# A change to a kernel

A Trainium2 kernel in raw Bass. Each change is traced through the code before it is run; then its result is given, and at the end why.

## The inputs

From the reference program:

~~~python
D_MODEL = 1024
BATCH = 1
SEQ = 256
DEPTH = 2
N_HEADS_ATTN = 8
HEAD_DIM = 64
N_KV_GROUPS = 2
HEADS_PER_GROUP = N_HEADS_ATTN // N_KV_GROUPS
D_ATTN = N_HEADS_ATTN * HEAD_DIM
D_KV = N_KV_GROUPS * HEAD_DIM
D_CONV = D_MODEL - D_ATTN
CONV_WIDTH = 3
CMP_BLOCK = 32
CMP_STRIDE = 16
CMP_OVERLAP = CMP_BLOCK // CMP_STRIDE
CMP_HIDDEN = 256
SEL_BLOCK = 64
SEL_RATIO = SEL_BLOCK // CMP_STRIDE
N_SELECT = 16
WINDOW = 512
Q_BLOCK = 128
ROPE_THETA = 500000.0
ROPE_DIM = HEAD_DIM // 4
D_FF = 2816
N_GATES = 3 * N_HEADS_ATTN
D_IN_PROJ = D_ATTN + 6 * D_KV + N_GATES + 3 * D_CONV
EPS = 1e-6
NEG_INF = -1e30
FORCE_SCORE = 1e9
MAX_POS_OFFSET = 1024
SCALE = 1.0 / math.sqrt(HEAD_DIM)
DEPTH_2 = 1
GRID_W = 64
CTX_LEN = 256
N_MOD = 6
F_GROUPS = 8
F_GROUP_DIM = 128
F_WIDTH = F_GROUPS * F_GROUP_DIM
D_INNER = 2 * D_MODEL
N_HEADS = D_INNER // HEAD_DIM
N_GROUPS = 4
HEADS_PER_GROUP_2 = N_HEADS // N_GROUPS
D_STATE = 128
BC_WIDTH = N_GROUPS * D_STATE
CONV_K = 5
CHUNK = 128
def setup_inputs(seed=0):
    out = dict(first_inputs(seed))
    for name, value in second_inputs(seed + 1).items():
        if name != "x":
            out[name + "_2"] = value
    return out
def setup_inputs(seed=0):
    import zlib
    import numpy as np
    out = dict(_drawn_inputs(seed))
    spreads = {}
    factors = {'cmp_pe_k': 8.0,
     'cmp_pe_v': 3.398,
     'ctx_2': 8.0,
     'c_ctx_2': 6.061,
     'b_mod_2': 3.707,
     'norm1_w_2': 7.136,
     'norm2_w_2': 3.548,
     'conv_b_2': 8.0,
     'd_skip_2': 64.0,
     'ssd_norm_w_2': 8.0,
     'b_router_2': 8.0,
     'b_gate_up_2': 8.0,
     'b_down_2': 42.027}
    for name, (base, spread) in spreads.items():
        noise = np.random.default_rng([zlib.crc32(name.encode()), seed]).standard_normal(out[name].shape)
        drawn = base * np.exp(spread * noise) if base else spread * noise
        out[name] = __import__('jax').numpy.asarray(drawn.astype(out[name].dtype))
    for name, factor in factors.items():
        out[name] = (out[name] * factor).astype(out[name].dtype)
    return out
~~~

## The kernel

This version passes the check below. Parts that the changes do not touch are left out, as marked.

~~~python
import numpy as np
import concourse.bass as bass
from concourse import mybir
F32 = mybir.dt.float32
F32R = mybir.dt.float32r
I32 = mybir.dt.int32
U32 = mybir.dt.uint32
ALU = mybir.AluOpType
ACT = mybir.ActivationFunctionType
AX = mybir.AxisListType
P = 128
SEQ = 256
MT = SEQ // P
D = 1024
KD = D // P
# ... lines 16 to 18 left out
CHUNK = 4096
RING = 3
HALF = CHUNK // 2
N_HI = 4
H, DK, G = 8, 64, 2
D_FF = 2816
N_GU = D_FF // 512
FF_TAIL = D_FF - 512 * N_GU
KF = D_FF // P
N_DOWN = -(-KF // 4)
# ... lines 29 to 32 left out
ROPE_HALF = 8
Z_COLS = 1304
assert FF_TAIL == 256 and KF == 22
# ... lines 36 to 38 left out
NH2, HD2, NG2, NSTATE = 32, 64, 4, 128
BC = NG2 * NSTATE
OFF_BF, OFF_BB, OFF_DT = 2048, 2560, 3072
# ... lines 42 to 47 stand in the diff
    "mixer_dve": "angle rotated dup u xb cmp_hidT cmp_vb cmp_s cmp_step cmp_sub cmp_p conv att_step mod_copied mod_added att_sum cmp_added u_scaled o_scaled",
    "mixer_pe": "cmp_turned cmp_kv cmp_scores cmp_p_turned cmp_o mod_turned xc_first bg_first",
    "mixer_act": "rope cmp_hid gates cmp_exp cmp_pT cmp_o_out kT kc2 qT",
    "second_dve": "mod_T tap cx_lo dt xw_c xw h1 h_decayed decay yo y_sum y z_mul AB_even uT_lo y_lo hx_lo g0 gated mix mix_lo o_gained",
# ... lines 52 to 57 left out
}.items() for name in names.split()}
# ... lines 59 to 67 left out
    def up(self, name, *key):
        step = 16 if name.startswith("dma_") else 1
        sem = self.sem(name)
        count = self.n[SHARED.get(name, name)] = self.n[SHARED.get(name, name)] + step
        if key:
            assert (name, key) not in self.marks, (name, key)
            self.marks[name, key] = count
        return sem, step
    def at(self, name, *key, back=0):
        sem, n = self.sem(name), self.known.get((name, key), 1)
        return sem, self.value(name, n, back)
# ... lines 79 to 99 left out
def view(t, off, *dims):
    n = int(np.prod(dims))
    a = t[:, off:off + n]
    if len(dims) == 1:
        return a
    names = "abcd"[:len(dims)]
    return a.rearrange(f"p ({' '.join(names)}) -> p {' '.join(names)}", **dict(zip(names, dims)))
# ... lines 107 to 129 left out
def constants_2():
# ... lines 131 to 138 left out
    c["slot"] = np.tile(i[None, :], (P, 1))
# ... lines 140 to 150 left out
    at, off = {}, 0
    for k, v in c.items():
        at[k] = (off, v.shape[1])
        off += v.shape[1]
    return at, np.concatenate([v.astype(np.float32) for v in c.values()], axis=1)
# ... lines 156 to 170 left out
class Half:
    def __init__(self, h, k, width, chunk, j):
        self.h, self.buf, self.k, self.width, self.chunk, self.j = h, h % N_HI, k, width, chunk, j
# ... lines 174 to 179 stand in the diff
        self.s = Signals(nc, known)
        self.stat = self.sb("stat", [P, 64])
        self.rope = self.sb("rope", [P, 2, MT, ROPE_HALF])
        ring_f, ring_r = self.both("ring", RING * CHUNK)
        self.ring = [ring_f[:, i * CHUNK:(i + 1) * CHUNK] for i in range(RING)]
        self.ring_lo = [ring_r[:, i * CHUNK:(i + 1) * CHUNK] for i in range(RING)]
        self.split_f, split_r = self.both("split", N_HI * HALF)
        self.split = [split_r[:, i * HALF:(i + 1) * HALF] for i in range(N_HI)]
        self.bank = [nc.alloc_psum_tensor(f"bank{i}", [P, 512], F32) for i in range(8)]
        self.x = self.sb("x", [P, MT, D])
        self.xf, self.xr = self.both("xT", 2 * KD * SEQ)
        self.xT = [view(self.xr, j * KD * SEQ, KD, SEQ) for j in range(2)]
# ... lines 192 to 194 left out
        self.cols = self.sb("cols", [P, D])
# ... lines 196 to 206 left out
        at = self.nc.sbuf_base
# ... lines 208 to 213 left out
    def plan_stream(self):
        t = self.t
        self.chunks, self.halves, self.in_slot, self.used, self.n_slots = [], [], [None] * RING, {}, RING
        n_ffn = 2 * N_GU + 1 + N_DOWN
        for layer in range(DEPTH):
            for part in range(3):
                if part == 1:
                    self.plan_mixer(t["stream1"][layer, n_ffn:n_ffn + 10], t["stream2"][6 * layer:6 * layer + 6])
                    continue
                at = 0 if part == 0 else n_ffn + 10
                for c in range(2 * N_GU + 1):
                    self.add_chunk(t["stream1"][layer, at + c], KD, 512, True)
                for c in range(N_DOWN):
                    n = min(4, KF - 4 * c)
# ... lines 228 to 238 stand in the diff
            self.add_chunk(t["stream2"][c], 4, D, True)
        self.raw = [chunk for chunk in self.chunks if not chunk.halves]
        self.pe_raw = self.pe_half = self.act_half = self.dve_half = 0
    def plan_mixer(self, own, mod):
        for c, w in enumerate((512, 512, Z_COLS - 1024, 512, 512)):
            self.add_chunk(own[c, :, 0:KD * w], KD, w, True)
        for c in range(2):
            self.add_chunk(own[6 + c], 16, CMP_HIDDEN, False)
        self.add_chunk(own[5], KD, 512, True)
        for c in range(6):
            self.add_chunk(mod[c], KD, 512, False)
            if c == 3:
                u_part = self.add_chunk(own[9], 4, D, True)
                self.used[u_part.c] = u_part.c + 2.5
        self.add_chunk(own[8], 4, D, True)
    def add_chunk(self, src, kt, width, split, by_column=False):
        slot = min(range(self.n_slots), key=lambda i: self.used[self.in_slot[i].c] if self.in_slot[i] else i - RING)
        chunk = self.in_slot[slot] = Chunk(len(self.chunks), src, kt, width, slot, self.in_slot[slot])
        self.used[chunk.c] = chunk.c
        self.chunks.append(chunk)
        if split:
            n = 2 if kt * width > HALF else 1
            for j in range(n):
                half = Half(len(self.halves), kt if by_column else kt // n, width // n if by_column else width, chunk, j)
                chunk.halves.append(half)
                self.halves.append(half)
        return chunk
    def sp_stream(self):
        sp, up = self.nc.sync, self.s.up
# ... lines 268 to 276 stand in the diff
                n = half.k * half.width
                if half.h:
                    sp.dma_start(self.ring[ch.slot][:, half.j * HALF:half.j * HALF + n],
                                 ch.src[:, half.j * n:(half.j + 1) * n]).then_inc(*up(f"dma_ring{ch.slot}_{half.j}", ch.c))
    def free_at(self, chunk, j):
        return self.s.at("half_used", chunk.halves[min(j, len(chunk.halves) - 1)].h) if chunk.halves else self.raw_at(chunk.c)
    def raw_at(self, c):
        return self.s.at("raw_used", c)
    def raw_up(self, c):
        return self.s.up("raw_used", c)
    def part(self, half, ring):
        return ring[half.chunk.slot][:, half.j * HALF:half.j * HALF + half.k * half.width]
    def act_split(self, n=1):
        act, at, up = self.nc.scalar, self.s.at, self.s.up
        for half in self.halves[self.act_half:self.act_half + n]:
            if half.h == 0:
                act.wait_ge(*at("dma_first_half", 0))
            else:
                act.wait_ge(*at(f"dma_ring{half.chunk.slot}_{half.j}", half.chunk.c))
            if half.h >= N_HI:
                act.wait_ge(*at("half_used", half.h - N_HI))
            hi = self.split[half.buf][:, 0:half.k * half.width]
            act.copy(hi, self.part(half, self.ring)).then_inc(*up("half_hi", half.h))
# ... lines 300 to 311 stand in the diff
        if wait:
            self.pe_wait_half(half)
# ... lines 314 to 326 stand in the diff
        return mm
    def pe_wide(self, actT, banks, freed, turned=None):
        pe, at, up = self.nc.tensor, self.s.at, self.s.up
        k0 = 0
        while k0 < KD:
            half, w = self.pe_take()
            for m in range(MT):
# ... lines 334 to 337 left out
                for k in range(half.k):
                    mm = self.matmul3(self.bank[banks[m]][:, 0:half.width], actT,
                                      (slice(None), k0 + k, slice(m * P, (m + 1) * P)), w, (slice(None), k),
# ... lines 341 to 345 left out
        pe, at, up = self.nc.tensor, self.s.at, self.s.up
# ... lines 347 to 367 left out
    def pe_deep(self, actT, kt, part_ready, st, between, inside=None):
        pe, at, up = self.nc.tensor, self.s.at, self.s.up
# ... lines 370 to 385 left out
        self.mm = self.matmul3(self.bank[2 * m + h][:, :], actT, (slice(None), k_at, slice(m * P, (m + 1) * P)),
                               w, (slice(None), k, slice(h * 512, (h + 1) * 512)), k_at == k_first, k_at == k_last)
    def pe_last(self, actT, k0, st, part_ready, inside=None):
        pe, at, up = self.nc.tensor, self.s.at, self.s.up
        parts = [self.pe_take(wait=False) for j in range(2)]
        a, b = self.tiles
        if self.next is None:
# ... lines 393 to 395 left out
        for i, (j, k, m) in enumerate(order):
# ... lines 397 to 400 left out
                pe.wait_ge(*at(*part_ready(m, k0 + 2 * j + k)))
            for h in range(2):
                self.pe_deep_part(actT, k0 + 2 * j + k, None, m, h, w, k, k0 + 3)
# ... lines 404 to 410 stand in the diff
            elif j not in [o[0] for o in order[i + 1:]]:
                mm.then_inc(*up("half_used", half.h))
        return "half_used", half.h
    def act_rstd(self, st, src, width, col):
        act, at, up = self.nc.scalar, self.s.at, self.s.up
        for m in range(MT):
            if m:
                act.wait_ge(*at("sum_sq", st, m - 1))
            act.activation(self.squares[:, 0:width], src[:, m, :], ACT.Square, scale=width ** -0.5,
                           accum_out=self.stat[:, col + m:col + m + 1]).then_inc(*up("sum_sq", st, m))
    def pool_rstd(self, st, col):
        pool, at, up = self.nc.gpsimd, self.s.at, self.s.up
        s = self.stat[:, col:col + MT]
        pool.wait_ge(*at("sum_sq", st, MT - 1))
        pool.tensor_scalar(s, s, EPS, None, ALU.add).then_inc(*up("mean_sq", st))
        pool.wait_ge(*at("mean_sq", st))
        pool.tensor_tensor(s, s, self.stat[:, 62:62 + MT], ALU.pow).then_inc(*up("rstd", st))
    def pool_rstd_of(self, st, col, m):
        pool, at, up = self.nc.gpsimd, self.s.at, self.s.up
# ... lines 430 to 435 left out
        act, at, up = self.nc.scalar, self.s.at, self.s.up
# ... lines 437 to 440 left out
        dve, at, up = self.nc.vector, self.s.at, self.s.up
# ... lines 442 to 444 left out
    def pe_turn(self, st, src, kt, waits):
        pe, at, up = self.nc.tensor, self.s.at, self.s.up
# ... lines 447 to 458 left out
        act, at, up = self.nc.scalar, self.s.at, self.s.up
# ... lines 460 to 470 left out
    def dve_turn_lo(self, st, gain, dst, kt):
        dve, at, up = self.nc.vector, self.s.at, self.s.up
        for q in range(kt // 2):
            b = 4 + q % 4
            dve.wait_ge(*at("turn_hi", st, q))
            if gain is None:
                both = self.bank[b][:, :].rearrange("p (k n) -> p k n", k=2)
                dve.tensor_tensor(dst[1][:, 2 * q:2 * q + 2, :], both, dst[0][:, 2 * q:2 * q + 2, :].bitcast(F32),
                                  ALU.subtract).then_inc(*up("turn_lo", st, q))
# ... lines 480 to 486 left out
        pe, at, up = self.nc.tensor, self.s.at, self.s.up
# ... lines 488 to 493 left out
        act, at, up = self.nc.scalar, self.s.at, self.s.up
# ... lines 495 to 499 left out
    def dve_turn_x(self, st, gain, m, h):
        dve, at, up = self.nc.vector, self.s.at, self.s.up
        dve.wait_ge(*at("turn_hi", st, m, h))
        for k in range(4):
            to = (slice(None), 4 * h + k, slice(m * P, (m + 1) * P))
# ... lines 505 to 509 left out
        act, at, up = self.nc.scalar, self.s.at, self.s.up
# ... lines 511 to 522 left out
        pool, at, up = self.nc.gpsimd, self.s.at, self.s.up
# ... lines 524 to 529 left out
    def dve_joint(self, st):
        dve, at, up = self.nc.vector, self.s.at, self.s.up
        dve.wait_ge(*at("dma_row", st))
        for m in self.tiles:
            for h in range(2):
                cols = slice(h * 512, (h + 1) * 512)
                dve.wait_ge(*at("post_sq", st, m, h))
                dve.tensor_tensor(self.hout[:, m, cols], self.bank[2 * m + h][:, :], self.row[:, cols],
                                  ALU.mult).then_inc(*up("hout", st, m, h))
            dve.wait_ge(*at("post_rstd", st, m))
            for h in range(2):
                cols = slice(h * 512, (h + 1) * 512)
                dve.wait_ge(*at("hout", st, m, h))
# ... lines 543 to 553 left out
        self.hout = view(self.work, off + 4096, MT, D)
# ... lines 555 to 561 left out
        at = self.layer * N_LAYER_COLS + LAYER_COLS[name][0]
        return self.cols[:, at:at + 8]
    def pool_ffn(self, st, before, post_row):
        if before:
            self.nc.gpsimd.wait_ge(*self.s.at("x_new", before, self.tiles_in[1], 1))
# ... lines 567 to 572 left out
        pe, at, up = self.nc.tensor, self.s.at, self.s.up
# ... lines 574 to 609 left out
    def act_ffn(self, st):
        act, at, up = self.nc.scalar, self.s.at, self.s.up
# ... lines 612 to 628 left out
        for i in range(N_GU + 1):
            width = 512 if i < N_GU else FF_TAIL
# ... lines 631 to 642 left out
            self.act_split(1 if i < N_GU else 2)
            if i == 1 and not self.before:
# ... lines 645 to 652 left out
                self.act_scaled("ctx", self.ctx, self.ctx, 2)
        hidden_hi(N_GU, FF_TAIL)
        if self.last_ffn:
# ... lines 656 to 662 stand in the diff
    def dve_ffn(self, st):
        dve, at, up = self.nc.vector, self.s.at, self.s.up
        if not self.before:
            self.dve_split(1)
            dve.wait_ge(*at("dma_first", 0))
            dve.wait_ge(*at("dma_cols", 0))
            for h in range(2):
                if h:
                    self.dve_split(1)
                for m in range(MT):
                    self.dve_turn_x(st, self.gain, m, h)
        self.dve_split(2)
        if not self.before:
            self.dve_rope()
        def hidden_lo(i, width):
            for j2 in range(0, width // P, 2):
# ... lines 679 to 681 left out
                dve.tensor_tensor(lo, self.bank[6 + q % 2][:, :].rearrange("p (a b) -> p a b", a=2), hi.bitcast(F32),
                                  ALU.subtract).then_inc(*up("hT_lo", st, q))
        for i in range(N_GU + 1):
            width = 512 if i < N_GU else FF_TAIL
# ... lines 686 to 690 left out
            for m in range(MT):
                up_part = (self.bank[self.up_banks(i)[m]][:, :] if i < N_GU
                           else self.bank[self.gate_banks(i)[m]][:, width:2 * width])
                dve.wait_ge(*at("silu", st, i, m))
                dve.scalar_tensor_tensor(self.hid[i % 2][:, m, 0:width], up_part, self.stat[:, m:m + 1],
                                         self.sig[i % 2][:, m, 0:width], ALU.mult, ALU.mult).then_inc(*up("hid", st, i, m))
            if i:
                hidden_lo(i - 1, 512)
            self.dve_split(1 if i < N_GU else 2)
# ... lines 700 to 702 left out
                self.dve_scaled("ctx", self.ctx, self.ctx, 2)
        hidden_lo(N_GU, FF_TAIL)
        if self.last_ffn:
# ... lines 706 to 713 stand in the diff
    def ffn(self, st, before, pre, post_row, following):
        self.ffn_views()
        self.st, self.last_ffn = st, following is None
        self.before, self.gain, self.next = before, self.gain_of(pre), following
        self.tiles_in, self.tiles = (1, 0) if before and before[0] == "m" else (0, 1), (0, 1)
        self.gate_done, self.up_done = [None] * (N_GU + 1), [None] * (N_GU + 1)
        self.pool_ffn(st, before, post_row)
# ... lines 721 to 724 left out
        act, at, up = self.nc.scalar, self.s.at, self.s.up
# ... lines 726 to 737 left out
        dve, at, up, last = self.nc.vector, self.s.at, self.s.up, self.s.last
# ... lines 739 to 769 left out
    def dve_rotate(self, dst, src, m, nh, tmp, key):
        dve, up, last = self.nc.vector, self.s.up, self.s.last
        cos, sin = (spread(self.rope[:, i, m, :], 1, nh) for i in range(2))
        x1, x2 = src[:, :, 0:ROPE_HALF], src[:, :, ROPE_HALF:2 * ROPE_HALF]
# ... lines 774 to 777 left out
        dve.tensor_tensor(dst[:, :, 0:ROPE_HALF], t[0], t[1], ALU.subtract).then_inc(*up("rotated"))
# ... lines 779 to 781 left out
        at = [0]
# ... lines 783 to 805 left out
        at[0] = scratch
# ... lines 807 to 809 left out
        self.hout = view(self.work, 1024, MT, D)
# ... lines 811 to 815 left out
    def pool_mixer(self, st, before, post_row, conv_row):
        pool, at, up = self.nc.gpsimd, self.s.at, self.s.up
        pool.wait_ge(*at("x_new", before, 1, 1))
# ... lines 819 to 839 left out
        for i, src in enumerate(srcs):
# ... lines 841 to 844 left out
        pe, at, up, bank = self.nc.tensor, self.s.at, self.s.up, self.bank
# ... lines 846 to 862 left out
        pe, at, up, bank = self.nc.tensor, self.s.at, self.s.up, self.bank
        b, m, g = self.units[i]
        pe.wait_ge(*at("p", st, i))
        for half in range(2):
# ... lines 867 to 876 left out
        pe, at, up = self.nc.tensor, self.s.at, self.s.up
# ... lines 878 to 889 left out
        pe, at, up, bank, ident = self.nc.tensor, self.s.at, self.s.up, self.bank, self.ident
# ... lines 891 to 944 left out
        pe, at, up = self.nc.tensor, self.s.at, self.s.up
# ... lines 946 to 948 left out
        for j, (half, w) in enumerate(self.bg_parts):
# ... lines 950 to 958 left out
        pe, up = self.nc.tensor, self.s.up
# ... lines 960 to 966 left out
        pe, at = self.nc.tensor, self.s.at
# ... lines 968 to 972 left out
        pe, at, up = self.nc.tensor, self.s.at, self.s.up
# ... lines 974 to 982 left out
        pe, at, up = self.nc.tensor, self.s.at, self.s.up
        pe.wait_ge(*at("p", st, 7))
        pe.wait_ge(*at("turn_lo", (st, "u"), 1))
        half, w = self.pe_take()
# ... lines 987 to 994 left out
    def pe_compress(self, st):
        pe, at, up, bank = self.nc.tensor, self.s.at, self.s.up, self.bank
        pe.wait_ge(*at("xb", st))
        pe.wait_ge(*at("kc2", st, 0))
        chunks = [self.pe_take_raw() for kv in range(2)]
        for j in range(16):
            for kv in range(2):
                ch, w = chunks[kv]
                mm = pe.matmul(bank[6][32 * kv:32 * kv + 32, 0:CMP_HIDDEN],
                               self.xb[kv][:, j].rearrange("p a b -> p (a b)"), w[:, j, :], start=(j == 0), stop=(j == 15))
                if j == 15:
                    mm.then_inc(*self.raw_up(ch.c))
        self.cmp_chunk = [ch.c for ch, w in chunks]
    def pe_compressed_turn(self, st):
        pe, at, up = self.nc.tensor, self.s.at, self.s.up
# ... lines 1010 to 1016 left out
        pe, at, up, bank = self.nc.tensor, self.s.at, self.s.up, self.bank
# ... lines 1018 to 1027 left out
        pe, at, up, bank = self.nc.tensor, self.s.at, self.s.up, self.bank
# ... lines 1029 to 1039 left out
        pe, at, up = self.nc.tensor, self.s.at, self.s.up
# ... lines 1041 to 1047 left out
        pe, at, up = self.nc.tensor, self.s.at, self.s.up
# ... lines 1049 to 1052 left out
    def pe_mod(self, st, n):
        pe, at, up, bank = self.nc.tensor, self.s.at, self.s.up, self.bank
        c = self.mod_at + n
        ch, w = self.pe_take_raw()
# ... lines 1057 to 1065 left out
        mm.then_inc(*self.raw_up(ch.c))
        self.mod_chunk[c] = ch.c
    def pe_mod_turn(self, st, n):
        pe, at, up, bank = self.nc.tensor, self.s.at, self.s.up, self.bank
# ... lines 1070 to 1073 left out
        elif n in (3, 4):
# ... lines 1075 to 1079 left out
    def dve_mod(self, n):
        dve, at, up = self.nc.vector, self.s.at, self.s.up
        c = self.mod_at + n
        dve.wait_ge(*self.raw_at(self.mod_chunk[c]))
# ... lines 1084 to 1087 left out
        dve, at, up = self.nc.vector, self.s.at, self.s.up
# ... lines 1089 to 1095 left out
        act, at, up = self.nc.scalar, self.s.at, self.s.up
# ... lines 1097 to 1109 left out
        act, up = self.nc.scalar, self.s.up
# ... lines 1111 to 1113 left out
        act, at = self.nc.scalar, self.s.at
# ... lines 1115 to 1120 left out
        act, at, up = self.nc.scalar, self.s.at, self.s.up
# ... lines 1122 to 1125 left out
    def act_mixer(self, st):
        act, at, up, bank = self.nc.scalar, self.s.at, self.s.up, self.bank
# ... lines 1128 to 1154 left out
        act.wait_ge(*self.raw_at(self.cmp_chunk[0]))
        act.wait_ge(*self.raw_at(self.cmp_chunk[1]))
# ... lines 1157 to 1194 left out
        act, at, up = self.nc.scalar, self.s.at, self.s.up
# ... lines 1196 to 1200 left out
        act, at, up = self.nc.scalar, self.s.at, self.s.up
# ... lines 1202 to 1207 left out
    def dve_turn_o(self, st, m):
        dve, at, up = self.nc.vector, self.s.at, self.s.up
        dve.wait_ge(*at("turn_hi", (st, "o"), m))
        for k in range(4):
            to = (slice(None), k, slice(m * P, (m + 1) * P))
# ... lines 1213 to 1216 left out
        dve, at, up = self.nc.vector, self.s.at, self.s.up
# ... lines 1218 to 1221 left out
        act, at, up = self.nc.scalar, self.s.at, self.s.up
# ... lines 1223 to 1231 left out
        dve, at, up = self.nc.vector, self.s.at, self.s.up
# ... lines 1233 to 1241 left out
        dve, at, up = self.nc.vector, self.s.at, self.s.up
# ... lines 1243 to 1251 left out
        dve, at, up, last = self.nc.vector, self.s.at, self.s.up, self.s.last
# ... lines 1253 to 1270 left out
        dve, at, up = self.nc.vector, self.s.at, self.s.up
# ... lines 1272 to 1279 left out
        dve, at, up, last, bank = self.nc.vector, self.s.at, self.s.up, self.s.last, self.bank
# ... lines 1281 to 1371 left out
        dve, at, up = self.nc.vector, self.s.at, self.s.up
# ... lines 1373 to 1378 left out
        dve, at, up = self.nc.vector, self.s.at, self.s.up
# ... lines 1380 to 1383 left out
    def dve_compressed_scores(self, st):
        dve, at, up, last, att = self.nc.vector, self.s.at, self.s.up, self.s.last, self.att
# ... lines 1386 to 1398 left out
        dve.tensor_tensor(s3, s3, smax.unsqueeze(2).broadcast_to([P, 16, NCP]), ALU.subtract).then_inc(*up("cmp_sub", st))
    def dve_compressed_p(self, st):
        dve, at, up, last, att = self.nc.vector, self.s.at, self.s.up, self.s.last, self.att
# ... lines 1402 to 1417 left out
        pool, at, up, last = self.nc.gpsimd, self.s.at, self.s.up, self.s.last
# ... lines 1419 to 1429 left out
        dve, at, up = self.nc.vector, self.s.at, self.s.up
# ... lines 1431 to 1435 left out
        self.before, self.next = before, following
# ... lines 1437 to 1443 left out
    def second_views(self):
        def w(off, *dims):
            return view(self.work, off, *dims)
        def wr(off, *dims):
            return view(self.work_r, off, *dims)
# ... lines 1449 to 1453 left out
        at = -(-(1024 + n2 + N_COLS_2) // 32) * 32
# ... lines 1455 to 1458 left out
        self.g1, self.g2 = self.row, self.cols
        self.ctx = w(20480, MT, D)
# ... lines 1461 to 1476 stand in the diff
        self.y = w(18432, MT, D_INNER)
        self.yo, self.cbT = w(22528, 512), [w(23040 + i * P, P) for i in range(2)]
        self.dec = [w(11264 + i * 512, 4, P) for i in range(2)]
        self.B = w(0, 2, BC)
        self.BT = [view(self.xf, d * 2048, NG2, SEQ) for d in range(2)]
        self.CT = [view(self.xf, d * 2048 + 1024, NG2, SEQ) for d in range(2)]
# ... lines 1483 to 1510 left out
        pool, up, t = self.nc.gpsimd, self.s.up, self.t
# ... lines 1512 to 1516 left out
        act, at, up = self.nc.scalar, self.s.at, self.s.up
# ... lines 1518 to 1521 left out
        for src, dst in ((self.ident, self.ident_r), (self.con["neg_f"], self.neg_r[0]), (self.con["neg_b"], self.neg_r[1])):
# ... lines 1523 to 1578 left out
    def dve_context_lo(self):
        dve, at, up = self.nc.vector, self.s.at, self.s.up
        dve.wait_ge(*at("cx_hi", 0))
        dve.wait_ge(*self.raw_at(self.dt_chunk[0]))
        dve.tensor_tensor(self.cx[1], self.src[0], self.cx[0].bitcast(F32), ALU.subtract).then_inc(*up("cx_lo", 0))
# ... lines 1584 to 1590 stand in the diff
        return self.s.at("half_used", self.conv_half[n]) if n % 2 else self.s.at("conv_mm", n)
    def pe_conv(self, n):
        pe, at, up = self.nc.tensor, self.s.at, self.s.up
        if n % 2 == 0:
# ... lines 1595 to 1604 stand in the diff
            pe.wait_ge(*at("hx_lo" if n else "cx_lo", 0))
        x, cols = self.conv_src(n), slice(n % 2 * P, (n % 2 + 1) * P)
        for k in range(KD):
            for i, (y, z) in enumerate(((0, 0), (0, 1), (1, 0))):
# ... lines 1609 to 1613 left out
    def pe_conv_turn(self, n):
# ... lines 1615 to 1617 left out
        before = [i for i in range(n) if i % 2 == n % 2 and self.conv_turns(i)]
        pe.wait_ge(*(at("turn_out", before[-1]) if before else at("hout", self.before, 1, n)))
# ... lines 1620 to 1631 left out
    def act_conv(self, n):
        act, at, up = self.nc.scalar, self.s.at, self.s.up
        kind, a, j, block = self.blocks[n]
        act.wait_ge(*at("tap", n))
# ... lines 1636 to 1651 left out
    def dve_conv(self, n):
# ... lines 1653 to 1656 left out
        for tap in (0, 1, 3, 4):
            s = tap - 2
            to = acc[:, max(0, -s):SEQ - max(0, s)]
            if tap:
                dve.wait_ge(*last("tap"))
            dve.scalar_tensor_tensor(to, src[:, max(0, s):SEQ - max(0, -s)], wt[:, tap:tap + 1], to, ALU.mult,
# ... lines 1663 to 1675 stand in the diff
        pe.wait_ge(*at("dt", "dA", s))
        for t in range(MT):
            for d, tri in ((0, self.con["tri_f"]), (1, self.con["tri_b"])):
                c0 = (2 * t + d) * NH2
                pe.matmul(bank[5][:, c0:c0 + NH2], tri, dA[:, t, d, :], start=True, stop=True)
        pe.matmul(bank[5][:, 128:256], self.con["ones"], flat(dA), start=True, stop=True).then_inc(*up("cumsum", s))
    def act_softplus(self, s):
        act, at, up, last = self.nc.scalar, self.s.at, self.s.up, self.s.last
        tmp = self.tmp2
        act.wait_ge(*at("dt", "raw", s))
        act.activation(tmp, flat(self.T[s]["dt"]), ACT.Abs).then_inc(*up("softplus"))
        act.wait_ge(*last("softplus"))
        act.activation(tmp, tmp, ACT.Exp, scale=-1.0).then_inc(*up("softplus"))
        if s == 0:
            act.activation(self.a_neg, self.col2["a_log"], ACT.Exp).then_inc(*up("softplus"))
        act.wait_ge(*last("softplus"))
        act.activation(tmp, tmp, ACT.Ln, bias=1.0).then_inc(*up("softplus", s))
    def act_dt(self, s):
        act, at, up = self.nc.scalar, self.s.at, self.s.up
        T = self.T[s]
        act.wait_ge(*at("dt", "ends", s))
        if s:
            act.activation(flat(T["nb"]), flat(T["nb"]), ACT.Ln).then_inc(*up("d_exp"))
            act.activation(flat(T["d_in"]), flat(T["acs"]), ACT.Exp).then_inc(*up("d_exp"))
            act.activation(flat(T["d_all"]), flat(T["d_all"]), ACT.Exp).then_inc(*up("d_exp"))
        act.activation(flat(T["dX"]), flat(T["dX"]), ACT.Exp).then_inc(*up("d_exp", s))
    def dve_dt_raw(self, s):
        dve, up = self.nc.vector, self.s.up
        dve.wait_ge(*self.raw_at(self.dt_chunk[s]))
        dve.tensor_tensor(self.T[s]["dt"].rearrange("p t d h -> p t (d h)"),
                          self.bank[5][:, 256:384].rearrange("p (t n) -> p t n", t=MT),
                          spread(self.col2["dt_bias"], 1, MT), ALU.add).then_inc(*up("dt", "raw", s))
    def dve_dt_step(self, s):
        dve, at, up, last = self.nc.vector, self.s.at, self.s.up, self.s.last
        T = self.T[s]
        dtf = flat(T["dt"])
        dve.wait_ge(*at("softplus", s))
        dve.tensor_scalar(dtf, dtf, 0.0, None, ALU.max).then_inc(*up("dt"))
        dve.wait_ge(*last("dt"))
        dve.tensor_tensor(dtf, dtf, self.tmp2, ALU.add).then_inc(*up("dt"))
        dve.wait_ge(*last("dt"))
        dve.scalar_tensor_tensor(T["dA"].rearrange("p t d h -> p t (d h)"), T["dt"].rearrange("p t d h -> p t (d h)"),
                                 -1.0, spread(self.a_neg, 1, MT), ALU.mult, ALU.mult).then_inc(*up("dt", "dA", s))
    def dve_dt_ends(self, s):
        dve, at, up, last = self.nc.vector, self.s.at, self.s.up, self.s.last
        T, total = self.T[s], self.bank[5][:, 128:256].rearrange("p (t d h) -> p t d h", t=MT, d=2)
        dve.wait_ge(*at("cumsum", s))
        dve.tensor_copy(flat(T["acs"]), self.bank[5][:, 0:128]).then_inc(*up("dt"))
        if s:
            dve.tensor_copy(flat(T["d_all"]), self.bank[5][:, 128:256]).then_inc(*up("dt"))
            dve.tensor_scalar(flat(T["nb"]), flat(T["dt"]), 1e-30, None, ALU.max).then_inc(*up("dt"))
        dve.wait_ge(*last("dt"))
        dve.tensor_tensor(T["dX"], total, T["acs"], ALU.subtract).then_inc(*(up("dt", "ends", s) if s else up("dt")))
        if s == 0:
            dve.wait_ge(*last("dt"))
            for d, t in ((0, 0), (1, 1)):
                i = dve.tensor_tensor(T["dX"][:, t, d], T["dX"][:, t, d], total[:, 1 - t, d], ALU.add)
            i.then_inc(*up("dt", "ends", s))
    def dve_dt_last(self, s):
        dve, at, up = self.nc.vector, self.s.at, self.s.up
        T = self.T[s]
        dve.wait_ge(*at("d_exp", s))
        if s:
            dve.tensor_tensor(flat(T["nb"]), flat(T["nb"]), flat(T["acs"]), ALU.subtract).then_inc(*up("dt", "nb"))
        dve.tensor_tensor(flat(T["dX"]), flat(T["dX"]), flat(T["dt"]), ALU.mult).then_inc(*up("dt", "dX", s))
# ... lines 1741 to 1744 left out
    def pe_state_ctx(self, g):
        pe, at, up = self.nc.tensor, self.s.at, self.s.up
        if g == 0:
            pe.wait_ge(*at("turn_even", "x1", 5))
            pe.wait_ge(*at("turn_odd", "x1", 7))
        pe.wait_ge(*at("xw_c", g))
        for d in range(2):
            if g:
                pe.wait_ge(*at("h0", d, g - 1))
            for t in range(MT):
                mm = pe.matmul(self.bank[6 + d][:, :], self.Bc[d][:, t, g * P:(g + 1) * P], self.xw_c[d][t],
                               start=(t == 0), stop=(t == MT - 1))
            mm.then_inc(*up("state_c", d, g))
    def act_state_ctx(self, g):
        act, at, up = self.nc.scalar, self.s.at, self.s.up
        for d in range(2):
            act.wait_ge(*at("state_c", d, g))
            act.copy(self.h_st[d][:, g * 512:(g + 1) * 512], self.bank[6 + d][:, :]).then_inc(*up("h0", d, g))
# ... lines 1763 to 1773 left out
    def x_after(self, m):
        return ("x_new", self.before, m, 1)
    def pe_projections(self):
        pe, at = self.nc.tensor, self.s.at
        for n in range(56):
            if n == 12:
                pe.wait_ge(*at("turn_even", "x1", 5))
# ... lines 1781 to 1800 stand in the diff
                self.act_conv_turn(n - 3)
            if n % 2 == 0:
                self.act_split(1)
            if n == 1:
                for m in range(MT):
                    act.wait_ge(*at(*self.x_after(m)))
                    act.wait_ge(*self.s.last("post_sq" if m == 0 else "sum_sq"))
                    act.activation(self.squares[:, 0:D], self.x[:, m, :], ACT.Square, scale=D ** -0.5,
                                   accum_out=self.stat[:, 4 + m:5 + m]).then_inc(*up("sum_sq", "x1", m))
            elif n == 3:
# ... lines 1811 to 1822 stand in the diff
        self.act_conv_turn(54)
        self.act_conv_turn(55)
# ... lines 1825 to 1841 stand in the diff
                self.dve_turn_odd("x1", self.gain1[:, 0], self.mod_T[:, 0, :, 0], self.src[1])
            if n in (14, 18, 22, 26):
                self.dve_xw_ctx((n - 14) // 4)
            elif n == 15:
                dve.wait_ge(*at("hx_hi", 0))
                dve.wait_ge(*self.raw_at(self.dt_chunk[1]))
# ... lines 1848 to 1854 stand in the diff
            pool.wait_ge(*at("turn_out", 43 + 4 * g))
            skip = self.col2["d_skip"][:, 8 * g:8 * g + 8].unsqueeze(2).broadcast_to([P, 8, HD2])
            for m in range(MT):
                cols = slice(g * 512, (g + 1) * 512)
                pool.tensor_tensor(self.heads8(self.y[:, m, cols]), self.heads8(self.X[:, m, cols]), skip,
                                   ALU.mult).then_inc(*up("y_skip", m, g))
    def pe_piece(self, p):
# ... lines 1862 to 1868 left out
        if j == 0:
            pe.wait_ge(*(at("z_out", c - 1, m) if c else at("tap", 54 + m)))
# ... lines 1871 to 1993 left out
    def pe_dense(self):
# ... lines 1995 to 2010 left out
        for i, part in enumerate((2, 5)):
            for h in range(2):
# ... lines 2013 to 2016 left out
                mm.then_inc(*up("g_spread", part, h))
# ... lines 2018 to 2090 left out
    def act_dense(self):
# ... lines 2092 to 2107 left out
        for i, (part, dst) in enumerate(((2, self.g1), (5, self.g2))):
            for h in range(2):
                act.wait_ge(*at("g_spread", part, h))
                act.copy(dst[:, h * 512:(h + 1) * 512], bank[4 + 2 * i + h][:, :]).then_inc(*up("g_out", part, h))
# ... lines 2112 to 2136 left out
    def dve_dense(self):
# ... lines 2138 to 2149 left out
        for g in range(8):
            dve.wait_ge(*at("uT_hi", g))
            dve.tensor_tensor(self.uT[1][:, g, :], bank[4 + g % 4][:, 0:SEQ], self.uT[0][:, g, :].bitcast(F32),
                              ALU.subtract).then_inc(*up("uT_lo", g))
# ... lines 2154 to 2181 left out
        def turned_lo(m, h):
            dve.wait_ge(*at("mix_hi", m, h))
            to = (slice(None), slice(4 * h, 4 * h + 4), slice(m * P, (m + 1) * P))
            dve.tensor_tensor(self.mixT[1][to], bank[4 + 2 * m + h][:, :].rearrange("p (k n) -> p k n", k=4),
                              self.mixT[0][to].bitcast(F32), ALU.subtract).then_inc(*up("mix_lo", m, h))
# ... lines 2187 to 2437 left out
    def sp_expert(self, first, key):
        sp, t = self.nc.sync, self.t
        at, up = self.s.at, self.s.up
        for q in range(6):
            if key == "next":
                sp.wait_ge(*at(f"w_used{q}", 0))
            sp.dma_start(self.slots[q], t["stream3"][first + q]).then_inc(*up(f"dma_w{q}", key))
# ... lines 2445 to 2486 left out
    def pe_pair(self, q, bank, lhsT, k0, start, stop):
        self.nc.tensor.wait_ge(*self.s.at(f"dma_w{q}", "next", back=1))
# ... lines 2489 to 2494 left out
    def pe_expert(self):
        pe, at, up, bank = self.nc.tensor, self.s.at, self.s.up, self.bank
        pe.wait_ge(*at("xg_left", "next", back=1))
        pe.wait_ge(*at("xg_right", "next", back=1))
        for part in range(2):
            for c in range(2):
                self.pe_pair(2 * part + c, part, lambda k: self.xg[:, k, :], 4 * c, c == 0, False)
            if part == 0:
                pe.wait_ge(*at("PW", "next", back=1))
# ... lines 2504 to 2506 left out
            mm.then_inc(*up("gate_up", part))
# ... lines 2508 to 2517 left out
        pe.wait_ge(*at("Pm", "next"))
# ... lines 2519 to 2577 left out
    def sp_first_expert(self):
        sp, at, up = self.nc.sync, self.s.at, self.s.up
        for q in (2, 5, 0, 1, 3, 4):
            if q < RING:
                sp.wait_ge(*self.free_at(self.in_slot[q], 1))
            if q == 2:
                sp.wait_ge(*at("half_used", self.first_piece + 19))
            elif q == 5:
                sp.wait_ge(*at("mix_turned", 1, 1))
            elif q >= RING:
                sp.wait_ge(*at("half_used", max(half.h for half in self.halves if half.buf // 2 == q - RING)))
            sp.dma_start(self.slots[q], self.t["stream3"][q]).then_inc(*up(f"dma_w{q}", "first"))
    def experts(self):
# ... lines 2591 to 2594 left out
        before = dict(s.n)
# ... lines 2596 to 2654 left out
    def sp_end(self):
        sp, at, up, t = self.nc.sync, self.s.at, self.s.up, self.t
        for m in range(MT):
            for h in range(2):
                cols = slice(h * 512, (h + 1) * 512)
                sp.wait_ge(*at("final", m, h))
                sp.dma_start(t["out"][m * P:(m + 1) * P, cols], self.end[:, m, cols]).then_inc(*up("dma_out", m, h))
        sp.wait_ge(*at("dma_out", MT - 1, 1))
    def begin(self):
        sp, pool, act, dve, pe = self.nc.sync, self.nc.gpsimd, self.nc.scalar, self.nc.vector, self.nc.tensor
        at, up, t = self.s.at, self.s.up, self.t
        pos_i = view(self.work, WORK - 256, MT).bitcast(I32)
        sp.dma_start(self.ring[0][:, 0:HALF], self.chunks[0].src[:, 0:HALF]).then_inc(*up("dma_first_half", 0))
        sp.dma_start(self.consts, t["consts1"]).then_inc(*up("dma_first"))
        sp.dma_start(self.x[:, :, :], t["x"].rearrange("(m p) d -> p m d", p=P)).then_inc(*up("dma_first", 0))
# ... lines 2670 to 2677 left out
    def build(self):
# ... lines 2679 to 2686 left out
        before = [None, *stages]
# ... lines 2688 to 2831 left out
~~~

## The check

Each version is built for the chip and then run in the instruction-level simulator with its race detector on. The run must end, and the outputs must be finite and agree with the reference within bounds. A version can fail by a data race, a semaphore race, a deadlock, NaN or inf, wrong values, a read of memory that it has not written, or a refusal by the build. The simulator fills memory that was never written with NaN and refuses most reads of bytes that still belong to an earlier tile.

## Change 1, to the kernel above

~~~diff
--- before.py
+++ after.py
@@ -42,6 +42,7 @@
 OFF_CF, OFF_CB, OFF_Z, OFF_F, OFF_GF, OFF_GS = 3136, 3648, 4160, 6208, 7232, 8256
 N_EXP, TOP_K = 32, 4
 N_MOD = 6
+FIRST_BY_DVE, POOL_HALVES = 2, 21
 SLOTS = 64
 ROUNDS = SEQ // SLOTS
 SHARED = {name: sem for sem, names in {
@@ -174,6 +175,7 @@
 class Chunk:
     def __init__(self, c, src, kt, width, slot, before):
         self.c, self.src, self.kt, self.width, self.slot, self.before, self.halves = c, src, kt, width, slot, before, []
+        self.j0 = 0
 class Kernel:
     def __init__(self, nc, t, known):
         self.nc, self.t = nc, t
@@ -228,11 +230,15 @@
                     self.add_chunk(t["stream1"][layer, at + 2 * N_GU + 1 + c, :, 0:n * D], n, D, True)
         n_mod = N_MOD * D // 512
         x_c, dt_c, bf_c, cf_c, bb_c, cb_c = [n_mod + c for c in range(4)], *(n_mod + c for c in range(4, 9))
-        for i, c in enumerate((dt_c, bf_c, bb_c, x_c[0], dt_c, *x_c[1:], bf_c, cf_c, bb_c, cb_c, *x_c)):
-            w = 2 * NH2 if c == dt_c else 512
-            self.add_chunk(t["stream2"][c, :, 0:KD * w], KD, w, c != dt_c, c != dt_c)
-            self.n_slots = RING - 1
+        last_2 = self.in_slot[2].before if len(self.in_slot[2].halves) == 1 else self.in_slot[2]
+        steps = Chunk(len(self.chunks), t["stream2"][dt_c, :, 0:KD * 2 * NH2], KD, 2 * NH2, 2, last_2)
+        steps.j0 = 1
+        self.chunks.append(steps)
+        self.n_slots = RING - 1
+        for c in (bf_c, bb_c, *x_c, bf_c, cf_c, bb_c, cb_c, *x_c):
+            self.add_chunk(t["stream2"][c], KD, 512, True, True)
         self.first_piece = len(self.halves)
+        self.pool_half = self.pool_first = self.first_piece - 28 + FIRST_BY_DVE
         for c in range(n_mod + 9, n_mod + 19):
             self.add_chunk(t["stream2"][c], KD, 512, True)
         for c in (n_mod + 23, n_mod + 24, *range(n_mod + 19, n_mod + 23), n_mod + 25, n_mod + 26):
@@ -268,9 +274,11 @@
         for ch in self.chunks:
             for j in range(0 if ch.halves else -(-ch.kt * ch.width // HALF)):
                 if ch.before:
-                    sp.wait_ge(*self.free_at(ch.before, j))
+                    sp.wait_ge(*self.free_at(ch.before, ch.j0 + j))
                 cols = slice(j * HALF, min((j + 1) * HALF, ch.kt * ch.width))
-                sp.dma_start(self.ring[ch.slot][:, cols], ch.src[:, cols]).then_inc(*up(f"dma_ring{ch.slot}_{j}", ch.c))
+                to = slice(ch.j0 * HALF + cols.start, ch.j0 * HALF + cols.stop)
+                sp.dma_start(self.ring[ch.slot][:, to], ch.src[:, cols]).then_inc(
+                    *up(f"dma_ring{ch.slot}_{ch.j0 + j}", ch.c))
             for half in ch.halves:
                 if ch.before:
                     sp.wait_ge(*self.free_at(ch.before, half.j))
@@ -300,12 +308,22 @@
             self.act_half += 1
     def dve_split(self, n=1):
         dve, at, up = self.nc.vector, self.s.at, self.s.up
+        if self.dve_half == self.pool_first:
+            self.dve_half += POOL_HALVES
         for half in self.halves[self.dve_half:self.dve_half + n]:
             hi = self.split[half.buf][:, 0:half.k * half.width]
             dve.wait_ge(*at("half_hi", half.h))
             dve.tensor_tensor(self.part(half, self.ring_lo), self.part(half, self.ring), hi.bitcast(F32),
                               ALU.subtract).then_inc(*up("half_lo", half.h))
             self.dve_half += 1
+    def pool_split(self):
+        pool, at, up = self.nc.gpsimd, self.s.at, self.s.up
+        half = self.halves[self.pool_half]
+        pool.wait_ge(*at("half_hi", half.h))
+        pool.tensor_tensor(self.part(half, self.ring_lo), self.part(half, self.ring),
+                           self.split_f[:, half.buf * HALF:(half.buf + 1) * HALF],
+                           ALU.subtract).then_inc(*up("half_lo_pool", half.h))
+        self.pool_half += 1
     def pe_take(self, wait=True):
         half = self.halves[self.pe_half]
         self.pe_half += 1
@@ -314,13 +332,14 @@
         hi = self.split[half.buf][:, 0:half.k * half.width]
         return half, [v.rearrange("p (k n) -> p k n", k=half.k) for v in (hi, self.part(half, self.ring_lo))]
     def pe_wait_half(self, half):
-        self.nc.tensor.wait_ge(*self.s.at("half_lo", half.h))
+        by_pool = self.pool_first <= half.h < self.pool_first + POOL_HALVES
+        self.nc.tensor.wait_ge(*self.s.at("half_lo_pool" if by_pool else "half_lo", half.h))
     def pe_take_raw(self):
         chunk = self.raw[self.pe_raw]
         self.pe_raw += 1
         for j in range(-(-chunk.kt * chunk.width // HALF)):
-            self.nc.tensor.wait_ge(*self.s.at(f"dma_ring{chunk.slot}_{j}", chunk.c))
-        return chunk, self.ring[chunk.slot][:, 0:chunk.kt * chunk.width].rearrange("p (k n) -> p k n", k=chunk.kt)
+            self.nc.tensor.wait_ge(*self.s.at(f"dma_ring{chunk.slot}_{chunk.j0 + j}", chunk.c))
+        return chunk, view(self.ring[chunk.slot], chunk.j0 * HALF, chunk.kt, chunk.width)
     def matmul3(self, out, a, a_at, w, w_at, start, stop):
         for n, (x, y) in enumerate(((0, 0), (0, 1), (1, 0))):
             mm = self.nc.tensor.matmul(out, a[x][a_at], w[y][w_at], start=start and n == 0, stop=stop and n == 2)
@@ -404,7 +423,7 @@
                 mm = self.mm
                 if m == b and j and self.next and h == 0:
                     self.pe_turn_x(self.next[0], a, k)
-            if inside and i == (1 if self.next else 3):
+            if inside and i == (1 if self.next else 0):
                 inside()
             if (j, m) not in [(o[0], o[2]) for o in order[i + 1:]] and j and m == a:
                 mm.then_inc(*up("first_tile", st))
@@ -656,7 +675,9 @@
             self.act_split(3)
             self.act_context_turned()
             self.act_context_hi()
-            self.act_split(KF // 2 - 5)
+            self.act_split(KF // 2 - 6)
+            self.act_softplus(0)
+            self.act_split(1)
         else:
             self.act_split(KF // 2 - 2)
         self.act_joint(st, self.down_done, 0.5)
@@ -706,8 +727,11 @@
             self.dve_split(3)
             self.dve_context_turned()
             self.dve_split(KF // 2 - 7)
+            self.dve_dt_raw(0)
             self.dve_context_lo()
-            self.dve_split(2)
+            self.dve_split(1)
+            self.dve_dt_step(0)
+            self.dve_split(1)
         else:
             self.dve_split(KF // 2 - 2)
         self.dve_joint(st)
@@ -1461,16 +1485,15 @@
         self.src = [w(14336, KD, SEQ), view(self.ring[2], 0, KD, SEQ)]
         self.cx = [wr(16384, KD, SEQ), wr(14336, KD, SEQ)]
         self.hx = [view(self.ring_lo[2], HALF, KD, SEQ), view(self.ring_lo[2], 0, KD, SEQ)]
-        self.dt_chunk = {}
         self.h_st = [w(3072 + d * D_INNER, D_INNER) for d in range(2)]
         self.X = w(7168, MT, D_INNER)
         self.xw_c = [[w(7168 + (2 * d + t) * 512, 512) for t in range(MT)] for d in range(2)]
         self.x1s = w(9216, MT, D)
         self.acc = [w(11264 + i * SEQ, SEQ) for i in range(3)]
         self.T = [{k: w(12032 + 128 * i, MT, 2, NH2) for i, k in enumerate(("dt", "dA", "acs", "dX"))},
-                  {k: w(12544 + 128 * i, MT, 2, NH2)
+                  {k: w(12736 + 128 * i, MT, 2, NH2)
                    for i, k in enumerate(("dt", "dA", "acs", "dX", "d_in", "d_all", "nb"))}]
-        self.a_neg, self.tmp2 = w(13440, 2 * NH2), w(13504, 128)
+        self.a_neg, self.tmp2 = w(12544, 2 * NH2), w(12608, 128)
         self.xw = w(13632, 512)
         self.Xc = [w(18432 + i * D, MT, 512) for i in range(2)]
         self.Bc = [w(20480 + d * D, MT, BC) for d in range(2)]
@@ -1584,7 +1607,7 @@
     def conv_src(self, n):
         return self.cx if n < 24 else self.hx
     def conv_bank(self, n):
-        return self.bank[(0, 1, 4)[n % 3]]
+        return self.bank[(4, 6, 7)[n] if n < 3 else (0, 1, 4)[n % 3]]
     def conv_turns(self, n):
         return self.blocks[n][0] != "C"
     def conv_at(self, n):
@@ -1595,10 +1618,10 @@
             self.conv_now = self.pe_take()
         half, w = self.conv_now
         self.conv_half[n] = half.h
-        if n >= 2:
-            pe.wait_ge(*(at("tap", n - 3) if n >= 3 else at("cx_lo", 0)))
-        else:
-            pe.wait_ge(*at("hout", self.before, 0, n))
+        if n >= 5:
+            pe.wait_ge(*at("tap", n - 3))
+        elif n >= 3:
+            pe.wait_ge(*at("hout", self.before, 0, n - 3))
         if n == 8:
             pe.wait_ge(*at("turn_even", "x1", 1))
         elif n in (0, 24):
@@ -1663,13 +1686,15 @@
                                      ALU.add).then_inc(*(up("tap", n) if tap == 4 else up("tap")))
     def pe_dt(self, s):
         pe = self.nc.tensor
-        ch, w = self.pe_take_raw()
-        self.dt_chunk[s] = ch.c
+        if s == 0:
+            ch, self.dt_weights = self.pe_take_raw()
+            self.dt_chunk = [ch.c, "steps of x1"]
+        w = self.dt_weights
         for t in range(MT):
             for k in range(KD):
                 mm = pe.matmul(self.bank[5][:, 256 + t * 64:256 + (t + 1) * 64], self.src[s][:, k, t * P:(t + 1) * P], w[:, k, :],
                                start=(k == 0), stop=(k == KD - 1))
-        mm.then_inc(*self.raw_up(ch.c))
+        mm.then_inc(*self.raw_up(self.dt_chunk[s]))
     def pe_cumsum(self, s):
         pe, at, up, bank = self.nc.tensor, self.s.at, self.s.up, self.bank
         dA = self.T[s]["dA"]
@@ -1781,20 +1806,20 @@
                 pe.wait_ge(*at("turn_odd", "x1", 7))
                 self.pe_dt(1)
             self.pe_conv(n)
-            if n in (1, 25):
+            if n in (0, 27):
                 self.pe_cumsum(n // 24)
             if n == 7:
                 self.pe_turn_whole("x1", self.x1s, [("scaled0", "x1"), ("scaled1", "x1"), ("dt", "ends", 0)])
-            if n in (16, 20, 24, 28):
-                self.pe_state_ctx((n - 16) // 4)
+            if n in (17, 21, 25, 29):
+                self.pe_state_ctx((n - 17) // 4)
         self.pe_conv_turn(54)
         self.pe_conv_turn(55)
     def act_projections(self):
         act, at, up = self.nc.scalar, self.s.at, self.s.up
         for n in range(56):
-            if n in (0, 24):
-                self.act_softplus(n // 24)
             self.act_conv_first(n)
+            if n == 1:
+                self.act_dt(0)
             if n:
                 self.act_conv(n - 1)
             if n >= 3 and self.conv_turns(n - 3):
@@ -1811,12 +1836,15 @@
                 self.act_scaled("x1", self.x, self.x1s, 4)
             elif n == 7:
                 self.act_turn_even("x1", self.gain1[:, 0], self.mod_T[:, 0, :, 0], self.src[1])
-            elif n in (2, 26):
-                self.act_dt(n // 24)
-            elif n in (16, 20, 24, 28):
-                self.act_state_ctx((n - 16) // 4)
-            elif n == 13:
+            elif n == 24:
+                self.act_softplus(1)
+            elif n == 29:
+                self.act_dt(1)
+            if n in (18, 22, 26, 30):
+                self.act_state_ctx((n - 18) // 4)
+            if n == 13:
                 act.wait_ge(*at("turn_odd", "x1", 7))
+                act.wait_ge(*self.raw_at(self.dt_chunk[1]))
                 act.copy(self.hx[0], self.src[1]).then_inc(*up("hx_hi", 0))
         self.act_conv(55)
         self.act_conv_turn(53)
@@ -1825,17 +1853,21 @@
     def dve_projections(self):
         dve, at, up = self.nc.vector, self.s.at, self.s.up
         for n in range(56):
-            if n in (0, 24):
-                self.dve_dt_raw(n // 24)
             self.dve_conv(n)
-            if n % 2 == 0:
+            if n >= 2 * POOL_HALVES and n % 2 == 0:
                 self.dve_split(1)
-            if n in (0, 24):
-                self.dve_dt_step(n // 24)
-            elif n in (2, 26):
-                self.dve_dt_ends(n // 24)
-            elif n in (3, 27):
-                self.dve_dt_last(n // 24)
+            if n == 0:
+                self.dve_dt_ends(0)
+            elif n == 2:
+                self.dve_dt_last(0)
+            elif n == 23:
+                self.dve_dt_raw(1)
+            elif n == 25:
+                self.dve_dt_step(1)
+            elif n == 28:
+                self.dve_dt_ends(1)
+            elif n == 30:
+                self.dve_dt_last(1)
             if n == 3:
                 self.dve_scaled("x1", self.x, self.x1s, 4)
             elif n == 7:
@@ -1848,7 +1880,10 @@
                 dve.tensor_tensor(self.hx[1], self.src[1], self.hx[0].bitcast(F32), ALU.subtract).then_inc(*up("hx_lo", 0))
     def pool_projections(self):
         pool, at, up = self.nc.gpsimd, self.s.at, self.s.up
-        self.pool_rstd("x1", 4)
+        for i in range(POOL_HALVES):
+            self.pool_split()
+            if i == 2:
+                self.pool_rstd("x1", 4)
         pool.wait_ge(*at("h0", 0, 3))
         pool.wait_ge(*at("h0", 1, 3))
         for g in range(NG2):
~~~

### Trace

1. The diff, in order.
 - Constants: FIRST_BY_DVE 2, POOL_HALVES 21. `Chunk` gains `j0`.
 - `plan_stream`: one "steps" chunk in ring slot 2, second half; 14 conv chunks follow on two slots; `pool_half` and `pool_first` are set.
 - `sp_stream`, `pe_take_raw`: offset by `j0`.
 - `dve_split` skips 21 halves; `pool_split` does them under `half_lo_pool`; `pe_wait_half` chooses the name.
 - `pe_last`: `inside` at i 0 instead of 3 when there is no next stage.
 - `act_ffn`, `dve_ffn`: dt raw, softplus and step of the context move into the FFN tail.
 - Views: T[1], `a_neg`, `tmp2` move. `conv_bank`: 4, 6, 7 for n below 3. `pe_conv`: waits change.
 - `pe_dt`: weights taken once. Projections on PE, ACT, DVE and Pool: work moves between trips.

2. Is the steps chunk placed safely? Its 8·64 = 512 columns go to ring[2][2048:2560]. With the reference depth of 2, a layer has 17 + 16 + 17 = 50 chunks, 100 in all. Each `u_part`, weighted `u_part.c + 2.5`, shifts the rotation by one slot, so late chunks sit in (c + 2) % 3: chunk 99 in slot 2, 98 in 1, 97 in 0, 96 in 2. Chunk 99 has two k tiles, 2048 columns, one half. Thus `last_2` is chunk 96, and the load waits for its second half, down half 5. `pe_last` takes down halves 9 and 10, so an early `inside` does not wait for a half that PE itself still owes. The semaphore is `dma_ring2_1` on both sides.

3. Who overwrites the steps weights? `hx[0]` is ring_lo[2] from HALF, the same bytes. ACT now has `act.wait_ge(*self.raw_at(self.dt_chunk[1]))` before that copy, and `pe_dt(1)` increments under "steps of x1". `src[1]` uses columns 0 to 2047 only. That overlap is closed.

4. Do the halves add up? Fourteen conv chunks give 28 halves. Pool takes conv halves 2 to 22. DVE's trips n = 42, 44, ..., 54 make 7 splits; at n = 42 `dve_half == self.pool_first`, provided DVE had finished halves 0 and 1 before, and it jumps to 23. The old code made 28 splits there, equal to 21 + 7. PE takes half 23 at n = 46. Pool's operands are all [P, 2048] in SBUF (8·256), which is legal for an engine without PSUM access.

5. Are the FFN-tail orders acyclic? ACT splits 3 + 5, softplus, 1; DVE splits 3 + 4, raw, lo, 1, step, 1; both make 9 as before. `dve_dt_raw` waits for `raw_used`, after DVE has served the down halves that PE needs. `act_softplus` waits for that raw, and `dve_dt_step` for softplus; DVE's split between needs a half that ACT issued before softplus. No cycle shows. The bodies of `ffn_views`, `inside` and the loading of `col2` are left out; whether those bytes are free and loaded by then cannot be decided from the printed lines.

6. Views: `a_neg` 12544 to 12607, `tmp2` 12608 to 12735, T[1] 12736 to 13631, and `xw` starts at 13632. No overlap.

7. Banks: conv 0 waits for `cx_lo`. DVE's context reads precede it, and ACT's precede `cx_hi`, which `dve_context_lo` awaits, so the context reads of 4, 6 and 7 are over. Conv 3 (bank 0) and 4 (bank 1) wait for `hout` 0,0 and 0,1, the readers of those banks. Conv 5 returns to bank 4 after tap 2, later than tap 0. `pe_cumsum(0)` waits for dA, which follows DVE's read of bank 5.

8. DVE `dt_ends(0)` at n = 0 waits for a cumsum issued after conv 0; ACT `act_dt(0)` at n = 1 waits for those ends; DVE `dt_last(0)` at n = 2 waits for ACT at n = 1. These run forward.

9. Pool's new order: three passes of `pool_split()`, then `if i == 2: self.pool_rstd("x1", 4)`. The passes wait for `half_hi` of conv halves 2, 3 and 4. Can ACT deliver half 4 without rstd? ACT's own trips: `if n % 2 == 0: self.act_split(1)`, and `elif n == 3:` followed by `self.act_scaled("x1", self.x, self.x1s, 4)`. Scaling x by its rstd consumes stat columns 4 and 5, which only `pool_rstd` completes; the waiting line in `act_scaled` is left out, but without the value the result cannot be formed.

10. So which conv half does ACT's split reach by n = 3? DVE enters the projections at conv half 2 (step 4). ACT's tail makes 9 splits as DVE's does, both close the gate loop with 1, or 2 on its last trip, and the old projections had both split at each even n. DVE's first FFN opens with 1 + 1 + 2 = 4; ACT has N_HI = 4 buffers and needs `half_used` of h - 4 for a fifth, so an opening of 4 is the match. The loop's other ACT splits are left out, so an extra lead is not excluded outright, though the visible counts agree. With equal lead:
 - n = 0: ACT splits conv half 2.
 - n = 1: sum of squares.
 - n = 2: half 3.
 - n = 3: `act_scaled`, needing rstd.
 - n = 4: half 4.

11. Followed through: Pool finishes halves 2 and 3, then stands at `pool.wait_ge(*at("half_hi", half.h))` for half 4. ACT stands at n = 3 for rstd. ACT's split of half 4 lies behind that wait in its own FIFO, and Pool's rstd behind half 4 in Pool's. Each queue is in order (the Trainium skill's PSUM page calls ScalarE, VectorE and GpSimdE queues strict FIFO), so neither can pass its own wait. DVE's `dve_scaled` at n = 3 stops too. In the older order rstd came first in `pool_projections`, so the cycle is new.

12. Remaining places: `pe_state_ctx` at n = 17 and ACT at n = 18 keep producer before consumer. Softplus(1) on ACT at 24 waits for raw at DVE 23, cumsum at PE 27 for the step at DVE 25, and ends at DVE 28 precede ACT 29; these are forward.

13. Weighing: the ACT and Pool cycle of steps 9 to 11 depends on no timing, only on ACT entering with two conv halves split, which the visible counts support. Unseen FFN-tail bytes are a lesser risk. The forecast is a run that stops with ACT waiting for rstd of x1 and Pool for the hi part of the fifth conv half.

Verdict before the run: it deadlocks (chance of passing: 27 in 100).

### Result

The version read memory that it had not written, or went out of bounds.

~~~text
RuntimeError: Attempt to read data for sbuf tensor split (id: 10) accessed memory that's potentially conflicting with
  - split_r_50 (line 212, 
~~~

## Trying a fix

The message, cut after "(line 212, ", refuses a read through tensor `split` (id 10) because its bytes belong to `split_r_50`; 212 goes with the latter. `self.both` gives `split_f` and `split_r` over one range. `act_split` writes hi through `self.split`, made of `split_r`. The change's `pool_split` reads that half through `self.split_f`; `dve_split` reads `self.split` with `hi.bitcast(F32)`. The cure must read the writer's tensor as F32, so Pool takes DVE's form. Its other input, `self.ring`, was written by DMA under that name. Likely hidden: steps 9 to 11 of the trace. With equal lead ACT splits conv half 4 at n = 4, behind n = 3's wait for rstd, while Pool wants it first. Rstd after conv halves 2 and 3 needs only ACT's trips 0 to 2.

~~~diff
--- before.py
+++ after.py
@@ -322,5 +322,5 @@
         pool.wait_ge(*at("half_hi", half.h))
         pool.tensor_tensor(self.part(half, self.ring_lo), self.part(half, self.ring),
-                           self.split_f[:, half.buf * HALF:(half.buf + 1) * HALF],
+                           self.split[half.buf][:, 0:half.k * half.width].bitcast(F32),
                            ALU.subtract).then_inc(*up("half_lo_pool", half.h))
         self.pool_half += 1
@@ -1883,5 +1883,5 @@
         for i in range(POOL_HALVES):
             self.pool_split()
-            if i == 2:
+            if i == 1:
                 self.pool_rstd("x1", 4)
         pool.wait_ge(*at("h0", 0, 3))
~~~

Pool then reads the same 2048 columns through the tensor that ACT wrote, as DVE already does, so the refusal should go. Rstd comes after two Pool halves, both split by ACT no later than n = 2, and before ACT's n = 3. No space or semaphore count changes. The remaining risk is a fault behind the first one: unprinted FFN-tail views, the loading of `col2`, or an order in a left-out wait. Chance of passing: 77 in 100.

The patched version passed the check.

The run bears out the name fault and accepts both hunks together; the patched version was not run on a chip. The first hunk only quiets the check: Pool reads the same bytes, under the name that ACT wrote. The second hunk moves rstd one Pool half earlier and has no part in the refusal. That a cycle was hidden rests on equal lead, a guess at ACT's left-out splits, and no run tested the `i == 1` hunk alone. The printed lines show no other place to mend.

## Why change 1 failed

The rule comes from the check's text: most reads of bytes that belong to one tensor are refused when made as another, even at the same address. Before the change DVE did this step, and its `hi.bitcast(F32)` changes the dtype but keeps the writer's tensor.

`pool.wait_ge(*at("half_hi", half.h))` already orders the read after the copy, so the bytes were the right ones and the objection is to the name alone.

On a chip. Only the checker objects to this; by the code and the pages no harm to the result on a chip follows (not run).

The trace in hindsight. Step 4 stopped too early: "Pool's operands are all [P, 2048] in SBUF (8·256), which is legal for an engine without PSUM access" is true as far as it goes. It checked shape and memory, but not whether the operand was read through the tensor that its writer used. The line that makes the pair by `both`, the `act.copy` into `self.split` and DVE's `hi.bitcast(F32)` all stood in print.

Step 11's "Pool finishes halves 2 and 3" is not what this run did, since a read by Pool was refused. Step 13's forecast, a run that stops at the two waits, did not come about either.

The cycle of steps 9 to 11 was never seen to happen, because the refusal ended the run. With equal lead, and if the left-out lines of `act_scaled` wait for rstd, it follows from the printed order: rstd after `i == 2` needs half 4, which ACT splits at n = 4, behind the scaling at n = 3. If ACT entered one half ahead, it would split half 4 at n = 2 and no such cycle would form. The patched version calls `pool_rstd` after halves 2 and 3, which is safe with either lead, so its pass does not tell which one holds.

To carry over. When a change adds or rewrites a read of bytes that have more than one tensor over them, check that it goes through the tensor that last wrote them. A slice or a `bitcast` of that tensor is allowed; to this checker another tensor over the same bytes is a separate owner.
